# A change to a kernel

A Trainium2 kernel in Tile. Each change is traced through the code before it is run; then its result is given, and at the end why.

## The inputs

From the reference program:

~~~python
D_MODEL = 2048
BATCH = 1
SEQ = 512
DEPTH = 1
D_MIX = D_MODEL
WIDTH_A = D_MIX // 2
WIDTH_B = D_MIX - WIDTH_A
CHUNK = 128
HEADS_A = 8
DH_A = WIDTH_A // HEADS_A
HEADS_B = 16
DH_B = WIDTH_B // HEADS_B
Q_BLOCK = 128
EPS = 1e-6
SPLIT_SIZES = (WIDTH_A, WIDTH_A, WIDTH_A, WIDTH_B, WIDTH_B, WIDTH_B, WIDTH_B, HEADS_B)
D_IN = sum(SPLIT_SIZES)
kernel_name = "hybrid_gmlp_forgetting_attn_block"
_drawn_inputs = setup_inputs
def setup_inputs(seed: int = 0) -> dict:
    key = jax.random.key(seed)
    ks = jax.random.split(key, 16)
    f32 = jnp.float32
    nrm = lambda k, shape: jax.random.normal(k, shape, dtype=f32)
    row_scale = (1.0 / jnp.sqrt(jnp.arange(1, CHUNK + 1, dtype=f32)))[None, None, :, None]
    b_f = jnp.linspace(1.0, 5.0, HEADS_B, dtype=f32)[None, :] + 0.1 * nrm(ks[11], (DEPTH, HEADS_B))
    return {
        "x": nrm(ks[0], (BATCH, SEQ, D_MODEL)),
        "c": nrm(ks[1], (BATCH, D_MODEL)),
        "norm_g": 1.0 + 0.1 * nrm(ks[2], (DEPTH, D_MODEL)),
        "w_ada": nrm(ks[3], (DEPTH, D_MODEL, 3 * D_MODEL)) * D_MODEL ** -0.5,
        "b_ada": 0.01 * nrm(ks[4], (DEPTH, 3 * D_MODEL)),
        "w_in": nrm(ks[5], (DEPTH, D_MODEL, D_IN)) * D_MODEL ** -0.5,
        "ln_v_g": 1.0 + 0.1 * nrm(ks[6], (DEPTH, WIDTH_A)),
        "ln_v_b": 0.01 * nrm(ks[7], (DEPTH, WIDTH_A)),
        "w_s": nrm(ks[8], (DEPTH, HEADS_A, CHUNK, CHUNK)) * row_scale,
        "b_s": 1.0 + 0.1 * nrm(ks[9], (DEPTH, HEADS_A, CHUNK)),
        "b_f": b_f,
        "w_out": nrm(ks[10], (DEPTH, D_MIX, D_MODEL)) * D_MIX ** -0.5,
        "final_g": 1.0 + 0.1 * nrm(ks[12], (D_MODEL,)),
    }
def setup_inputs(seed=0):
    import zlib
    import numpy as np
    out = dict(_drawn_inputs(seed))
    spreads = {}
    factors = {'b_ada': 4.974, 'ln_v_b': 8.0}
    for name, (base, spread) in spreads.items():
        noise = np.random.default_rng([zlib.crc32(name.encode()), seed]).standard_normal(out[name].shape)
        drawn = base * np.exp(spread * noise) if base else spread * noise
        out[name] = __import__('jax').numpy.asarray(drawn.astype(out[name].dtype))
    for name, factor in factors.items():
        out[name] = (out[name] * factor).astype(out[name].dtype)
    return out
~~~

## The kernel

This version passes the check below. Lines that stand in the diff are not repeated here, as marked.

~~~python
from contextlib import ExitStack
import concourse.bass as bass
import concourse.tile as tile
from concourse import mybir
from concourse.masks import make_identity
from concourse._compat import with_exitstack
F32 = mybir.dt.float32
F32R = mybir.dt.float32r
BF16 = mybir.dt.bfloat16
AF = mybir.ActivationFunctionType
ALU = mybir.AluOpType
AX = mybir.AxisListType
P = 128
S = 512
D = 2048
KB = D // P
NT = S // P
EPS = 1e-6
NEG = -1.0e30
U0, V0, G0, Q0, K0, VB0, GB0, F0 = 0, 1024, 2048, 3072, 4096, 5120, 6144, 7168
@with_exitstack
def trunk_kernel(
    ctx: ExitStack,
    tc: tile.TileContext,
    x: bass.AP,
    c: bass.AP,
    norm_g: bass.AP,
    w_ada: bass.AP,
    b_ada: bass.AP,
    w_in: bass.AP,
    ln_g: bass.AP,
    ln_b: bass.AP,
    w_s: bass.AP,
    b_s: bass.AP,
    b_f: bass.AP,
    w_out: bass.AP,
    final_g: bass.AP,
    out: bass.AP,
):
    nc = tc.nc
    ada_r = w_ada[0].rearrange("(kb p) (s n) -> p kb s n", p=P, s=3)
    win_r = w_in[0].rearrange("(kb p) n -> p kb n", p=P)
    wout_r = w_out[0].rearrange("(kb p) n -> p kb n", p=P)
    const = ctx.enter_context(tc.tile_pool(name="const", bufs=1))
    act = ctx.enter_context(tc.tile_pool(name="act", bufs=KB))
    wp = ctx.enter_context(tc.tile_pool(name="wp", bufs=2))
    gp_ = ctx.enter_context(tc.tile_pool(name="gp", bufs=1))
    ps = ctx.enter_context(tc.tile_pool(name="ps", bufs=4, space=bass.MemoryType.PSUM))
    def bank(tag, name):
        return ps.tile([P, 512], F32, tag=tag, name=name)
    def split(hi, lo, src):
        nc.scalar.activation(hi, src, AF.Copy)
# ... lines 53 to 65 stand in the diff
    nhalf = const.tile([P, 1], F32, name="nhalf")
    nc.vector.memset(nhalf, -0.5)
    def rsqrt_of(dst, src, mult):
        nc.vector.tensor_scalar(dst, src, mult, EPS, ALU.mult, ALU.add)
        nc.gpsimd.tensor_tensor(dst, dst, nhalf[:, 0:1], ALU.pow)
# ... lines 71 to 89 stand in the diff
            for j in range(nk):
                k = k0 + j
                nc.tensor.matmul(pt, hi[:, j, cs], hh[k], start=(k == first), stop=False)
                nc.tensor.matmul(pt, hi[:, j, cs], hl[k], start=False, stop=False)
                nc.tensor.matmul(pt, lo[:, j, cs], hh[k], start=False, stop=(k == last))
    def mm_toks(banks, w, hi, lo, ah, al, ks, first, last):
        for t in range(NT):
            tsl = slice(t * P, (t + 1) * P)
            for j, k in enumerate(ks):
                o = banks[t][:, 0:w]
                nc.tensor.matmul(o, ah[k][:, tsl], hi[:, j, :], start=(k == first), stop=False)
                nc.tensor.matmul(o, al[k][:, tsl], hi[:, j, :], start=False, stop=False)
                nc.tensor.matmul(o, ah[k][:, tsl], lo[:, j, :], start=False, stop=(k == last))
    def col_group(segs, evs, name):
        nb = sum(w for _, w in segs) // P
        banks = [bank("mm", f"{name}_{b}") for b in range(nb)]
        nk = 8 // nb
# ... lines 107 to 114 stand in the diff
    nc.sync.dma_start(rows[0:16, :], c[0].rearrange("(a b) -> a b", b=P))
    nc.sync.dma_start(rows[16:32, :], norm_g[0].rearrange("(a b) -> a b", b=P))
    nc.sync.dma_start(rows[32:64, :], b_ada[0, 0 : 2 * D].rearrange("(a b) -> a b", b=P))
    nc.sync.dma_start(rows[64:72, :], ln_g[0].rearrange("(a b) -> a b", b=P))
    nc.sync.dma_start(rows[72:80, :], ln_b[0].rearrange("(a b) -> a b", b=P))
    xt = []
    for t in range(NT):
        xx = st.tile([P, D], F32, tag=f"x{t}", name=f"x{t}")
        nc.sync.dma_start(xx, x[0, t * P : (t + 1) * P, :])
        xt.append(xx)
    cols_p = bank("x", "cols_p")
    nc.tensor.transpose(cols_p[:, 0:80], rows, ident[0:80, 0:80])
    cols = const.tile([P, 80], F32, name="cols")
    nc.vector.tensor_copy(cols, cols_p[:, 0:80])
    cT, ngT, bshT, bscT, lngb = (cols[:, 16 * i : 16 * (i + 1)] for i in range(5))
    sc = const.tile([P, KB], F32, name="sc")
    nc.scalar.activation(sc, cT, AF.Exp, scale=-1.0)
    nc.vector.tensor_scalar(sc, sc, 1.0, None, ALU.add)
    nc.vector.reciprocal(sc, sc)
    nc.vector.tensor_tensor(sc, sc, cT, ALU.mult)
    b1 = const.tile([P, KB], F32, name="b1")
    nc.vector.tensor_scalar(b1, bscT, 1.0, None, ALU.add)
    gs = const.tile([P, KB], F32, name="gs")
    sh = const.tile([P, KB], F32, name="sh")
    accs = {}
    def ada_step(q, k0, nk, i):
        w = nk * P
        per = 512 // w
        if i == 0:
            accs[q] = st.tile([P, 2, 512], F32, name=f"acc{q}", tag="acc", bufs=2)
        a = accs[q][:, :, 0:w]
        ga = st.tile([P, per, 2, w], F32, tag="ada", name=f"ada{q}_{i}", bufs=4)
        for s in range(2):
            nc.sync.dma_start(
                ga[:, :, s, :], ada_r[:, i * per : (i + 1) * per, s, k0 * P : k0 * P + w]
            )
        for j in range(per):
            kk = i * per + j
            if kk == 0:
                nc.vector.tensor_scalar(a, ga[:, j], sc[:, 0:1], None, ALU.mult)
            else:
                nc.vector.scalar_tensor_tensor(
                    a, ga[:, j], sc[:, kk : kk + 1], a, ALU.mult, ALU.add
                )
    def ada_steps(q, k0, nk):
        return [lambda i=i: ada_step(q, k0, nk, i) for i in range(KB * nk // 4)]
    xT = []
    def make_h(q, k0, nk):
        mp = bank("x", f"mod{q}")
        for s in range(2):
            for j in range(nk):
                nc.tensor.matmul(
                    mp[:, s * nk + j : s * nk + j + 1], accs[q][:, s, j * P : (j + 1) * P],
                    ones[:, 0:1], start=True, stop=True,
                )
        ks = slice(k0, k0 + nk)
        nc.vector.tensor_tensor(sh[:, ks], mp[:, 0:nk], bshT[:, ks], ALU.add)
        nc.vector.tensor_tensor(gs[:, ks], mp[:, nk : 2 * nk], b1[:, ks], ALU.add)
        nc.vector.tensor_tensor(gs[:, ks], gs[:, ks], ngT[:, ks], ALU.mult)
        for k in range(k0, k0 + nk):
            hh[k] = act.tile([P, S], F32R, tag="hh", name=f"hh{k}")
            hl[k] = act.tile([P, S], F32R, tag="hl", name=f"hl{k}")
            nc.scalar.activation(
                hh[k], xT[k], AF.Identity, bias=sh[:, k : k + 1], scale=gs[:, k : k + 1]
            )
            nc.scalar.activation(
                xT[k], xT[k], AF.Identity, bias=sh[:, k : k + 1], scale=gs[:, k : k + 1]
            )
            nc.vector.tensor_tensor(hl[k], xT[k], hh[k].bitcast(F32), ALU.subtract)
    CH = [(0, 2), (2, 2), (4, 4), (8, 4), (12, 4)]
    for f in ada_steps(0, *CH[0]):
        f()
    ssq = st.tile([P, NT], F32, name="ssq")
    rstd = st.tile([P, NT], F32, name="rstd")
    for t in range(NT):
        junk = st.tile([P, D], BF16, name=f"junk{t}", tag="junk")
        nc.scalar.activation(junk, xt[t], AF.Square, accum_out=ssq[:, t : t + 1])
        rsqrt_of(rstd[:, t : t + 1], ssq[:, t : t + 1], 1.0 / D)
        nc.scalar.activation(xt[t], xt[t], AF.Copy, scale=rstd[:, t : t + 1])
    for kb in range(KB):
        tp = bank("mm" if kb % 2 else "x", f"xTp{kb}")
        for t in range(NT):
            nc.tensor.transpose(
                tp[:, t * P : (t + 1) * P], xt[t][:, kb * P : (kb + 1) * P], ident
            )
        xk = act.tile([P, S], F32, tag="y", name=f"xT{kb}")
        nc.scalar.activation(xk, tp, AF.Copy)
        xT.append(xk)
    make_h(0, *CH[0])
    SETS = [
        [([(U0, 512)], [0, 1, 2, 3]), ([(U0 + 512, 384)], [4, 5, 6])],
        [([(U0 + 896, 128), (G0, 384)], [7, 8, 9, 10]), ([(G0 + 384, 384)], [11, 12, 13])],
    ]
    spt = [st.tile([P, 4, 512], F32, tag=f"x{i}", name=f"sp{i}") for i in range(4)]
    sp = [spt[b // 4][:, b % 4, :] for b in range(14)]
    spilled = [False] * 14
    cur = {}
    held = None
    first = {}
    NQ = len(CH)
# ... lines 215 to 228 stand in the diff
        nw = 2 * nk
        per = -(-len(adas) // max(1, nw - 2))
        for si, sid in enumerate(order):
            grp = SETS[sid]
            if held != sid:
                cur[sid] = [
                    [bank("mm" if len(bl) == 4 else "x", f"s{q}_{b}") for b in bl] for _, bl in grp
                ]
                first[sid] = k0
                held = sid
            spill_now = si == 0 and q + 1 < NQ
# ... lines 240 to 246 stand in the diff
                    mm_cols(cur[sid][gi], hi, lo, kk, 2, first[sid], last)
            if last is None:
                continue
            for gi, (segs, bl) in enumerate(grp):
                for b, pt in zip(bl, cur[sid][gi]):
                    if not spilled[b]:
                        nc.scalar.activation(sp[b], pt, AF.Copy)
                        spilled[b] = True
                    else:
                        nc.vector.tensor_tensor(sp[b], pt, sp[b], ALU.add)
# ... lines 257 to 274 stand in the diff
    vs = pb.tile([P, NT, 4, P], F32R, name="vs")
    wsh = pb.tile([P, 8 * P], F32R, name="wsh")
    wsl = pb.tile([P, 8 * P], F32R, name="wsl")
    OFF = [0, 512, 896, 1152]
    sgb = {}
    def halves(e):
        return (slice(0, 64), slice(64, 128)) if e == 0 else (slice(64, 128), slice(0, 64))
    def evac_gb(b):
        def f(pt):
# ... lines 284 to 291 stand in the diff
    def evac_q(b):
        def f(pt):
            for e in range(2):
# ... lines 295 to 304 stand in the diff
    def evac_k(b):
        def f(pt):
            for e in range(2):
                i = 2 * (b % 2) + e
                a, o = halves(e)
                s1, s2 = KS[i]
                nc.scalar.activation(s1[a], pt[a], AF.Copy)
# ... lines 312 to 385 stand in the diff
        ft = pb.tile([P, NT, 16], F32, name="ft")
        fp = bank("x", "fp")
        for t in range(NT):
            nc.scalar.activation(ft[:, t, :], banks[t][:, 256:272], AF.Copy)
            nc.tensor.transpose(fp[0:16, t * P : (t + 1) * P], ft[:, t, :], ident)
        f1 = pb.tile([16, S], F32, name="f1", tag="p", bufs=2)
        f2 = pb.tile([16, S], F32, name="f2", tag="p", bufs=2)
        f3 = pb.tile([16, S], F32, name="f3", tag="th", bufs=2)
        f4 = pb.tile([16, S], F32, name="f4", tag="th", bufs=2)
        nc.vector.tensor_scalar(f1, fp[0:16, :], bfc[:, 0:1], None, ALU.add)
        nc.scalar.activation(f2, f1, AF.Abs)
        nc.scalar.activation(f2, f2, AF.Exp, scale=-1.0)
        nc.vector.tensor_scalar(f3, f2, 1.0, None, ALU.add)
        nc.scalar.activation(f4, f3, AF.Ln)
        nc.vector.scalar_tensor_tensor(f2, f3, -1.0, f2, ALU.add, ALU.subtract)
        nc.vector.reciprocal(f3, f3)
        nc.vector.tensor_tensor(f2, f2, f3, ALU.mult)
        nc.vector.tensor_tensor(f4, f2, f4, ALU.subtract)
        nc.vector.scalar_tensor_tensor(f4, f1, 0.0, f4, ALU.min, ALU.add)
        nc.vector.memset(f1, 1.0)
        nc.vector.tensor_tensor_scan(f3, f1, f4, 0.0, ALU.mult, ALU.add)
        split(fsplit[:, 0, :], fsplit[:, 1, :], f3)
    gate = gp_.tile([P, 4, 512], F32, name="gate")
    def gate_step(g, i):
        ga = wp.tile([P, 2, 512], F32, tag="raw", name=f"gate{g}_{i}", bufs=4)
        nc.sync.dma_start(ga, ada_r[:, 2 * i : 2 * i + 2, 2, g * 512 : (g + 1) * 512])
        for j in range(2):
            kk = 2 * i + j
            a = gate[:, g, :]
            if kk == 0:
                nc.vector.tensor_scalar(a, ga[:, j], sc[:, 0:1], None, ALU.mult)
            else:
                nc.vector.scalar_tensor_tensor(a, ga[:, j], sc[:, kk : kk + 1], a, ALU.mult, ALU.add)
    def gate_sum(g):
        gsl = slice(2 * D + g * 512, 2 * D + (g + 1) * 512)
        bg = pb.tile([P, 512], F32, name=f"bg{g}", tag="th", bufs=2)
        nc.sync.dma_start(bg, b_ada[:, gsl].broadcast_to([P, 512]))
        gp = bank("x", f"gp{g}")
        nc.tensor.matmul(gp, ones, gate[:, g, :], start=True, stop=True)
        nc.vector.tensor_tensor(gate[:, g, :], gp, bg, ALU.add)
    bias2 = gp_.tile([P, 8, P], F32, name="bias2")
    def spatial_weights():
        ws = wp.tile([P, 8, P], F32, tag="raw", name="ws", bufs=4)
        nc.sync.dma_start(ws, w_s[0].rearrange("h t s -> t h s"))
        nc.sync.dma_start(
            bias2.rearrange("p h t -> p (h t)"),
            b_s.rearrange("a h t -> a (h t)").broadcast_to([P, 8 * P]),
        )
        nc.gpsimd.affine_select(
            out=ws, in_=ws, pattern=[[0, 8], [-1, P]], compare_op=ALU.is_ge,
            fill=0.0, base=0, channel_multiplier=1,
        )
        for i in range(2):
            wt = bank("x", f"wsT{i}")
            for j in range(4):
                nc.tensor.transpose(wt[:, j * P : (j + 1) * P], ws[:, 4 * i + j, :], ident)
            sl = slice(i * 512, (i + 1) * 512)
            wt32 = pb.tile([P, 512], F32, name=f"wt32_{i}", tag="p", bufs=2)
            nc.scalar.activation(wt32, wt, AF.Copy)
            split(wsh[:, sl], wsl[:, sl], wt32)
            rp = bank("x", f"rsw{i}")
            nc.tensor.matmul(rp, ones, wt32, start=True, stop=True)
            for j in range(4):
                h = 4 * i + j
                nc.vector.scalar_tensor_tensor(
# ... lines 451 to 458 stand in the diff
            for g in range(4):
                for i in range(8):
                    fillers.append(lambda g=g, i=i: gate_step(g, i))
                fillers.append(lambda g=g: gate_sum(g))
# ... lines 463 to 491 stand in the diff
        banks = [bank("mm", f"va{g}_{t}") for t in range(NT)]
# ... lines 493 to 536 stand in the diff
        fillers.pop(0)()
    for g in range(4):
        gsl = slice(g * 512, (g + 1) * 512)
        banks = [bank("mm", f"wo{g}_{t}") for t in range(NT)]
        for ki in range(0, KB, 2):
# ... lines 542 to 547 stand in the diff
            rr = act.tile([P, S], F32, tag="y", name=f"r{g}_{t}")
            nc.vector.tensor_tensor(rr, banks[t], gate[:, g, :], ALU.mult)
            r[t][g] = rr
        for t in range(NT):
            rr = r[t][g]
# ... lines 553 to 559 stand in the diff
        s1 = pb.tile([P, 1], F32, name=f"sf{t}")
        nc.vector.reduce_sum(s1, ssf[:, t, :], AX.X)
        rsqrt_of(s1, s1, 1.0 / D)
        for g in range(4):
            nc.vector.tensor_scalar(r[t][g], r[t][g], s1[:, 0:1], None, ALU.mult)
            nc.sync.dma_start(out[0, t * P : (t + 1) * P, g * 512 : (g + 1) * 512], r[t][g])
_INS = ["x", "c", "norm_g", "w_ada", "b_ada", "w_in", "ln_v_g", "ln_v_b", "w_s", "b_s", "b_f", "w_out", "final_g"]
_OUTS = [((1, 512, 2048), "float32")]
def kernel(**inputs):
    import numpy as _np
    import concourse.bacc as _bacc
    import concourse.tile as _tile
    from concourse import mybir as _mybir
    from concourse.bass_utils import run_bass_kernel_spmd as _run
    nc = _bacc.Bacc("TRN2", target_bir_lowering=False, num_devices=1, dynamic_dma_scratch_size=1024)
    arrays, args = {}, []
    for name in _INS:
        a = _np.ascontiguousarray(inputs[name])
        arrays[f"in_{name}_dram"] = a
        args.append(nc.dram_tensor(f"in_{name}_dram", a.shape, _mybir.dt.from_np(a.dtype), kind="ExternalInput").ap())
    for i, (shape, dtype) in enumerate(_OUTS):
        dt = _mybir.dt.from_np(_np.dtype(dtype))
        args.append(nc.dram_tensor(f"out_{i}_dram", shape, dt, kind="ExternalOutput").ap())
    with _tile.TileContext(nc) as tc:
        trunk_kernel(tc, *args)
    r = _run(nc, [arrays], core_ids=[0])
    return r.results[0]["out_0_dram"]
~~~

## The check

Each version is built for the chip and then run in the instruction-level simulator with its race detector on. The run must end, and the outputs must be finite and agree with the reference within bounds. A version can fail by a data race, a semaphore race, a deadlock, NaN or inf, wrong values, a read of memory that it has not written, or a refusal by the build. The simulator fills memory that was never written with NaN and refuses most reads of bytes that still belong to an earlier tile. Tile gives a tile its slot at its first write; tiles of one tag take their slots in the order in which the code first writes them, while other ready work may be reordered; a deadlock over slots is found when the kernel is built. The race detector takes semaphore waits and drains, with what follows from them, as order. Queue order serves between TensorE's matmuls and transposes, except in the row-tile case below; on another engine it does not order a compute instruction's write after an earlier compute instruction's read, whatever the distance. It also counts as data races, when nothing orders them, two engines on one PSUM bank and 32-partition quadrant, reads included; two matmuls from different row tiles of one tiling mode into one bank and quadrant; and two Pool instructions in which different Q7 cores both read or both write the same 16 partitions, the cores being counted from each operand's start partition. A wait on an engine's compute instruction covers its earlier compute instructions. Most reads of SBUF or PSUM bytes last written under another tensor's name are refused, padding included.

## Change 1, to the kernel above

~~~diff
--- before.py
+++ after.py
@@ -53,13 +53,17 @@
         nc.vector.tensor_tensor(lo, src, hi.bitcast(F32), ALU.subtract)
     ident = const.tile([P, P], F32, name="ident")
     make_identity(nc, ident)
-    ident_b = const.tile([P, P], BF16, name="ident_b")
-    nc.vector.tensor_copy(ident_b, ident)
-    mask = const.tile([P, P], BF16, name="mask")
-    nc.gpsimd.memset(mask, 0.0)
+    cmask = const.tile([P, S], BF16, name="cmask")
+    cmaskT = const.tile([P, P], BF16, name="cmaskT")
+    nc.gpsimd.memset(cmask, 0.0)
+    nc.gpsimd.memset(cmaskT, 0.0)
     nc.gpsimd.affine_select(
-        out=mask, in_=mask, pattern=[[-1, P]], compare_op=ALU.is_ge,
-        fill=NEG, base=0, channel_multiplier=1,
+        out=cmask[:, S - P : S], in_=cmask[:, S - P : S], pattern=[[-1, P]],
+        compare_op=ALU.is_ge, fill=-NEG, base=0, channel_multiplier=1,
+    )
+    nc.gpsimd.affine_select(
+        out=cmaskT, in_=cmaskT, pattern=[[1, P]], compare_op=ALU.is_ge,
+        fill=-NEG, base=0, channel_multiplier=-1,
     )
     ones = const.tile([P, P], F32, name="ones")
     nc.vector.memset(ones, 1.0)
@@ -71,19 +75,27 @@
     hh = [None] * KB
     hl = [None] * KB
     fillers = []
-    def w_tile(segs, k0, nk, src=win_r, name=""):
+    slots = []
+    WPRI = 150
+    EPRI = 150
+    def w_tile(segs, k0, nk, src=win_r, name="", pri=WPRI):
         n = sum(w for _, w in segs)
-        raw = wp.tile([P, nk, n], F32, tag="raw", name=f"raw_{name}", bufs=4)
-        o = 0
-        for c0, w in segs:
-            nc.sync.dma_start(raw[:, :, o : o + w], src[:, k0 : k0 + nk, c0 : c0 + w])
-            o += w
-        hi = wp.tile([P, nk, n], F32R, tag="whi", name=f"whi_{name}")
-        lo = wp.tile([P, nk, n], F32R, tag="wlo", name=f"wlo_{name}")
-        split(hi, lo, raw)
+        with tc.high_priority(offset=pri):
+            raw = wp.tile([P, nk, n], F32, tag="raw", name=f"raw_{name}", bufs=4)
+            o = 0
+            for c0, w in segs:
+                nc.sync.dma_start(raw[:, :, o : o + w], src[:, k0 : k0 + nk, c0 : c0 + w])
+                o += w
+            hi = wp.tile([P, nk, n], F32R, tag="whi", name=f"whi_{name}")
+            lo = wp.tile([P, nk, n], F32R, tag="wlo", name=f"wlo_{name}")
+            split(hi, lo, raw)
+        return hi, lo
+    def tick():
+        if slots:
+            for f in slots.pop(0):
+                f()
         if fillers:
             fillers.pop(0)()
-        return hi, lo
     def mm_cols(banks, hi, lo, k0, nk, first, last):
         for b, pt in enumerate(banks):
             cs = slice(b * P, (b + 1) * P)
@@ -107,8 +119,10 @@
         for k in range(0, KB, nk):
             hi, lo = w_tile(segs, k, nk, name=f"{name}_{k}")
             mm_cols(banks, hi, lo, k, nk, 0, KB - 1)
-        for b in range(nb):
-            evs[b](banks[b])
+            tick()
+        with tc.high_priority(offset=EPRI):
+            for b in range(nb):
+                evs[b](banks[b])
     st_cm = tc.tile_pool(name="st", bufs=1)
     st = st_cm.__enter__()
     rows = st.tile([80, P], F32, name="rows")
@@ -215,14 +229,16 @@
     y = [None] * KB
     def silu2(dst, pt, pool, name):
         th = pool.tile([P, S], F32, name=f"th_{name}", tag="th", bufs=2)
-        nc.scalar.activation(th, pt, AF.Tanh, scale=0.5)
+        ta = nc.scalar.activation(th, pt, AF.Tanh, scale=0.5)
         nc.vector.scalar_tensor_tensor(dst, th, 1.0, pt, ALU.add, ALU.mult)
+        return ta
     def new_y(b):
         y[b] = act.tile([P, S], F32, tag="y", name=f"y{b}")
     def evac_g(b, pt, pool):
         sg = pool.tile([P, S], F32, name=f"sgA{b}", tag="sgB", bufs=3)
-        silu2(sg, pt, pool, f"a{b}")
+        ta = silu2(sg, pt, pool, f"a{b}")
         nc.vector.scalar_tensor_tensor(y[b], sg, 0.5, y[b], ALU.mult, ALU.mult)
+        return ta
     for q, (k0, nk) in enumerate(CH):
         adas = ada_steps(q + 1, *CH[q + 1]) if q + 1 < NQ else []
         order = [0, 1] if q % 2 == 0 else [1, 0]
@@ -240,7 +256,7 @@
             last = k0 + nk - 1 if (spill_now or q + 1 == NQ) else None
             for kk in range(k0, k0 + nk, 2):
                 for gi, (segs, bl) in enumerate(grp):
-                    hi, lo = w_tile(segs, kk, 2, name=f"st{q}_{sid}_{gi}_{kk}")
+                    hi, lo = w_tile(segs, kk, 2, name=f"st{q}_{sid}_{gi}_{kk}", pri=0)
                     for f in adas[:per]:
                         f()
                     adas = adas[per:]
@@ -257,18 +273,20 @@
                     if q + 1 == NQ:
                         if b < 8:
                             new_y(b)
-                            nc.scalar.activation(y[b], sp[b], AF.Gelu)
+                            last_act = nc.scalar.activation(y[b], sp[b], AF.Gelu)
                         else:
-                            evac_g(b - 8, sp[b], st)
+                            last_act = evac_g(b - 8, sp[b], st)
         if q + 1 < NQ:
             make_h(q + 1, *CH[q + 1])
     st_cm.__exit__(None, None, None)
+    with tc.issue_after(last_act.ins):
+        nc.scalar.preload_act_table_set("natural_log_exp_and_others")
     pb = ctx.enter_context(tc.tile_pool(name="pb", bufs=1))
     QS = [[pb.tile([P, S], F32R, tag="qstk", bufs=8, name=f"q{i}_{j}") for j in range(2)] for i in range(4)]
     KS = [[pb.tile([P, S], F32R, tag="kstk", bufs=8, name=f"k{i}_{j}") for j in range(2)] for i in range(4)]
     for i in range(4):
         a0 = 64 if i % 2 == 0 else 0
-        for s_, v in ((QS[i][1], -1.0), (KS[i][1], 1.0)):
+        for s_, v in ((QS[i][1], 1.0), (KS[i][1], -1.0)):
             nc.gpsimd.memset(s_.bitcast(F32), 0.0)
             nc.gpsimd.memset(s_[a0 : a0 + 6, :].bitcast(F32), v)
     fsplit = pb.tile([16, 2, S], F32R, name="fsplit")
@@ -284,8 +302,8 @@
             sg = pb.tile([P, S], F32, name=f"sgB{b}", tag="sgB", bufs=3)
             th = pb.tile([P, S], F32, name=f"thB{b}", tag="th", bufs=2)
             nc.scalar.activation(th, pt, AF.Exp, scale=-1.0)
-            nc.vector.tensor_scalar(th, th, 1.0, None, ALU.add)
-            nc.vector.reciprocal(th, th)
+            nc.scalar.activation(th, th, AF.Ln, bias=1.0)
+            nc.scalar.activation(th, th, AF.Exp, scale=-1.0)
             nc.vector.tensor_tensor(sg, th, pt, ALU.mult)
             sgb[b] = sg
         return f
@@ -295,10 +313,10 @@
                 i = 2 * (b % 2) + e
                 a, o = halves(e)
                 s1, s2 = QS[i]
-                nc.scalar.activation(s2[a], pt[a], AF.Copy, scale=0.125)
-                nc.scalar.activation(s1[a], pt[a], AF.Copy, scale=0.125)
+                nc.scalar.activation(s2[a], pt[a], AF.Copy, scale=-0.125)
+                nc.scalar.activation(s1[a], pt[a], AF.Copy, scale=-0.125)
                 nc.vector.scalar_tensor_tensor(
-                    s1[o], pt[a], 0.125, s2[a].bitcast(F32), ALU.mult, ALU.subtract
+                    s1[o], pt[a], -0.125, s2[a].bitcast(F32), ALU.mult, ALU.subtract
                 )
                 nc.gpsimd.memset(s2[o.start : o.start + 2, :].bitcast(F32), 0.0)
         return f
@@ -312,74 +330,96 @@
                 nc.scalar.activation(s1[o], pt[a], AF.Copy)
                 nc.vector.tensor_tensor(s2[a], pt[a], s1[a].bitcast(F32), ALU.subtract)
         return f
-    def score_pair(u, p):
-        nm = pb.tile([P, 8], F32, name=f"nm{u}_{p}", tag="nm", bufs=2)
-        rs = pb.tile([P, 8], F32, name=f"rs{u}_{p}", tag="rs", bufs=2)
-        for e in range(2):
-            i = 2 * p + e
+    def attention_slots(u):
+        nms, rss, lts = {}, {}, {}
+        ptt = {}
+        def score_head(i):
+            p, e = divmod(i, 2)
+            if e == 0:
+                nms[p] = pb.tile([P, 8], F32, name=f"nm{u}_{p}", tag="nm", bufs=2)
+                rss[p] = pb.tile([P, 8], F32, name=f"rs{u}_{p}", tag="rs", bufs=2)
+            nm, rs = nms[p], rss[p]
             q1, q2 = QS[i]
             k1, k2 = KS[i]
             for t in range(NT):
                 n = (t + 1) * P
                 tsl = slice(t * P, n)
-                cx = 4 * e + t
+                cx = slice(4 * e + t, 4 * e + t + 1)
                 s_ = bank("x", f"s{u}_{i}_{t}")
                 nc.tensor.matmul(s_[:, 0:n], q1[:, tsl], k1[:, 0:n], start=True, stop=False)
-                nc.tensor.matmul(s_[:, 0:n], q2[:, tsl], k2[:, 0:n], start=False, stop=False)
-                nc.tensor.matmul(s_[:, tsl], ident_b, mask, start=False, stop=True)
-                nc.vector.reduce_max(nm[:, cx : cx + 1], s_[:, 0:n], AX.X, negate=True)
-                jk = pb.tile([P, S], BF16, name=f"j{u}_{i}_{t}", tag="jk", bufs=1)
+                nc.tensor.matmul(s_[:, 0:n], q2[:, tsl], k2[:, 0:n], start=False, stop=True)
+                nc.vector.tensor_tensor_reduce(
+                    out=s_[:, 0:n], in0=s_[:, 0:n], in1=cmask[:, S - n : S], scale=1.0,
+                    scalar=3.0e38, op0=ALU.add, op1=ALU.min, accum_out=nm[:, cx],
+                )
                 nc.scalar.activation(
-                    jk[:, 0:n], s_[:, 0:n], AF.Exp, bias=nm[:, cx : cx + 1],
-                    accum_out=rs[:, cx : cx + 1],
+                    s_[:, 0:n], s_[:, 0:n], AF.Exp, bias=nm[:, cx], scale=-1.0,
+                    accum_out=rs[:, cx],
                 )
-        nc.scalar.activation(rs, rs, AF.Ln)
-        nc.vector.tensor_tensor(nm, nm, rs, ALU.subtract)
-        lp = bank("x", f"lse{u}_{p}")
-        nc.tensor.transpose(lp[0:8, 0:P], nm, ident)
-        lt = pb.tile([8, 2, P], F32R, name=f"lt{u}_{p}", tag="lt", bufs=2)
-        split(lt[:, 0, :], lt[:, 1, :], lp[0:8, 0:P])
-        for e in range(2):
-            _, o = halves(e)
-            s2 = QS[2 * p + e][1]
-            for r_ in range(2):
-                nc.sync.dma_start(
-                    s2[o.start + r_ : o.start + r_ + 1, :].bitcast(F32),
-                    lt[4 * e : 4 * e + 4, r_, :].bitcast(F32),
-                )
-    def value_head(u, i):
-        h = 4 * u + i
-        b = 2 * u + i // 2
-        e = i % 2
-        q1, q2 = QS[i]
-        k1, k2 = KS[i]
-        pth = pb.tile([P, 1280], F32R, name=f"pth{h}", tag="pth")
-        ptl = pb.tile([P, 1280], F32R, name=f"ptl{h}", tag="ptl")
-        for j in range(NT):
-            n = S - j * P
-            ssl = slice(j * P, (j + 1) * P)
-            t_ = bank("x", f"t{h}_{j}")
-            nc.tensor.matmul(t_[:, 0:n], k1[:, ssl], q1[:, j * P : S], start=True, stop=False)
-            nc.tensor.matmul(t_[:, 0:n], k2[:, ssl], q2[:, j * P : S], start=False, stop=False)
-            nc.tensor.matmul(t_[:, 0:P], mask, ident_b, start=False, stop=True)
-            pr = pb.tile([P, S], F32, name=f"p{h}_{j}", tag="p", bufs=2)
-            nc.scalar.activation(pr[:, 0:n], t_[:, 0:n], AF.Exp)
-            osl = slice(OFF[j], OFF[j] + n)
-            split(pth[:, osl], ptl[:, osl], pr[:, 0:n])
-        op = bank("x", f"o{h}")
-        for buf in (pth, ptl):
+        def lse(p):
+            nm, rs = nms[p], rss[p]
+            nc.scalar.activation(rs, rs, AF.Ln)
+            nc.vector.tensor_tensor(nm, nm, rs, ALU.subtract)
+            lp = bank("x", f"lse{u}_{p}")
+            nc.tensor.transpose(lp[0:8, 0:P], nm, ident)
+            lt = pb.tile([8, 2, P], F32R, name=f"lt{u}_{p}", tag="lt", bufs=2)
+            split(lt[:, 0, :], lt[:, 1, :], lp[0:8, 0:P])
+            for e in range(2):
+                _, o = halves(e)
+                s2 = QS[2 * p + e][1]
+                for r_ in range(2):
+                    nc.sync.dma_start(
+                        s2[o.start + r_ : o.start + r_ + 1, :].bitcast(F32),
+                        lt[4 * e : 4 * e + 4, r_, :].bitcast(F32),
+                    )
+        def probs(i):
+            h = 4 * u + i
+            q1, q2 = QS[i]
+            k1, k2 = KS[i]
+            pth = pb.tile([P, 1280], F32R, name=f"pth{h}", tag="pth")
+            ptl = pb.tile([P, 1280], F32R, name=f"ptl{h}", tag="ptl")
+            ptt[i] = (pth, ptl)
             for j in range(NT):
-                nc.tensor.matmul(
-                    op[:, j * P : S], vs[:, j, i, :], buf[:, OFF[j] : OFF[j] + S - j * P],
-                    start=(buf is pth and j == 0), stop=(buf is ptl and j == NT - 1),
-                )
-        a, o = halves(e)
-        if e == 0:
-            new_y(8 + b)
-        tm = pb.tile([P, S], F32, name=f"tm{h}", tag="th", bufs=2)
-        nc.scalar.activation(tm[a], op[o], AF.Copy)
-        nc.vector.tensor_tensor(tm[a], op[a], tm[a], ALU.add)
-        nc.vector.tensor_tensor(y[8 + b][a], tm[a], sgb[b][a], ALU.mult)
+                n = S - j * P
+                ssl = slice(j * P, (j + 1) * P)
+                t_ = bank("x", f"t{h}_{j}")
+                nc.tensor.matmul(t_[:, 0:n], k1[:, ssl], q1[:, j * P : S], start=True, stop=False)
+                nc.tensor.matmul(t_[:, 0:n], k2[:, ssl], q2[:, j * P : S], start=False, stop=True)
+                nc.vector.tensor_tensor(t_[:, 0:P], t_[:, 0:P], cmaskT, ALU.add)
+                pr = pb.tile([P, S], F32, name=f"p{h}_{j}", tag="p", bufs=2)
+                nc.scalar.activation(pr[:, 0:n], t_[:, 0:n], AF.Exp, scale=-1.0)
+                osl = slice(OFF[j], OFF[j] + n)
+                split(pth[:, osl], ptl[:, osl], pr[:, 0:n])
+        def values(i):
+            h = 4 * u + i
+            b = 2 * u + i // 2
+            e = i % 2
+            pth, ptl = ptt[i]
+            op = bank("x", f"o{h}")
+            for buf in (pth, ptl):
+                for j in range(NT):
+                    nc.tensor.matmul(
+                        op[:, j * P : S], vs[:, j, i, :], buf[:, OFF[j] : OFF[j] + S - j * P],
+                        start=(buf is pth and j == 0), stop=(buf is ptl and j == NT - 1),
+                    )
+            a, o = halves(e)
+            if e == 0:
+                new_y(8 + b)
+            tm = pb.tile([P, S], F32, name=f"tm{h}", tag="th", bufs=2)
+            nc.scalar.activation(tm[a], op[o], AF.Copy)
+            nc.vector.tensor_tensor(tm[a], op[a], tm[a], ALU.add)
+            nc.vector.tensor_tensor(y[8 + b][a], tm[a], sgb[b][a], ALU.mult)
+        c_ = lambda f, *a: (lambda: f(*a))
+        return [
+            [c_(score_head, 0), c_(score_head, 1)],
+            [c_(lse, 0), c_(score_head, 2)],
+            [c_(score_head, 3)],
+            [c_(lse, 1), c_(probs, 0)],
+            [c_(values, 0), c_(probs, 1)],
+            [c_(values, 1), c_(probs, 2)],
+            [c_(values, 2), c_(probs, 3)],
+            [c_(values, 3)],
+        ]
     def forget(banks):
         bfc = pb.tile([16, 1], F32, name="bfc")
         nc.sync.dma_start(bfc, b_f.rearrange("a h -> h a"))
@@ -451,8 +491,27 @@
                     bias2[:, h, :], rp[:, j * P : (j + 1) * P], lngb[:, 8 + h : 9 + h],
                     bias2[:, h, :], ALU.mult, ALU.add,
                 )
+    def v_group(u):
+        c0 = u * 256
+        banks = [bank("mm", f"vb{u}_{t}") for t in range(NT)]
+        segs, nk = ([(VB0 + c0, 256)], 4) if u else ([(VB0, 256), (F0, 16)], 2)
+        w = sum(z for _, z in segs)
+        for k in range(0, KB, nk):
+            hi, lo = w_tile(segs, k, nk, name=f"vb{u}_{k}")
+            mm_toks(banks, w, hi, lo, hh, hl, list(range(k, k + nk)), 0, KB - 1)
+            tick()
+        with tc.high_priority(offset=EPRI):
+            for t in range(NT):
+                src = banks[t][:, 0:256].rearrange("p (i d) -> p i d", d=64)
+                for e in range(2):
+                    a, o = halves(e)
+                    split(vs[:, t, e::2, a], vs[:, t, e::2, o], src[:, e::2, :])
+        if u == 0:
+            forget(banks)
     for u in range(4):
         c0 = u * 256
+        if u == 0:
+            v_group(0)
         if u == 1:
             fillers.append(spatial_weights)
         if u == 2:
@@ -463,29 +522,15 @@
         col_group([(GB0 + c0, 256)], [evac_gb(2 * u), evac_gb(2 * u + 1)], f"gb{u}")
         col_group([(Q0 + c0, 256)], [evac_q(2 * u), evac_q(2 * u + 1)], f"q{u}")
         col_group([(K0 + c0, 256)], [evac_k(2 * u), evac_k(2 * u + 1)], f"k{u}")
-        banks = [bank("mm", f"vb{u}_{t}") for t in range(NT)]
-        segs, nk = ([(VB0 + c0, 256)], 4) if u else ([(VB0, 256), (F0, 16)], 2)
-        w = sum(z for _, z in segs)
-        for k in range(0, KB, nk):
-            hi, lo = w_tile(segs, k, nk, name=f"vb{u}_{k}")
-            mm_toks(banks, w, hi, lo, hh, hl, list(range(k, k + nk)), 0, KB - 1)
-        for t in range(NT):
-            src = banks[t][:, 0:256].rearrange("p (i d) -> p i d", d=64)
-            for e in range(2):
-                a, o = halves(e)
-                split(vs[:, t, e::2, a], vs[:, t, e::2, o], src[:, e::2, :])
-        if u == 0:
-            forget(banks)
         for i in range(4):
             a0 = 64 if i % 2 == 0 else 0
             h = 4 * u + i
             fs = fsplit[h : h + 1, :, :].bitcast(F32)
             nc.sync.dma_start(QS[i][1][a0 + 2 : a0 + 4, :].bitcast(F32), fs)
             nc.sync.dma_start(KS[i][1][a0 + 4 : a0 + 6, :].bitcast(F32), fs)
-        score_pair(u, 0)
-        score_pair(u, 1)
-        for i in range(4):
-            value_head(u, i)
+        if u:
+            v_group(u)
+        slots.extend(attention_slots(u))
     va = [[pb.tile([P, 512], F32, tag="qstk", bufs=8, name=f"va{t}_{g}") for g in range(2)] for t in range(NT)]
     vst = [pb.tile([P, 2, 6], F32, name=f"vst{t}") for t in range(NT)]
     for g in range(2):
@@ -493,44 +538,68 @@
         for k in range(0, KB, 2):
             hi, lo = w_tile([(V0 + g * 512, 512)], k, 2, name=f"va{g}_{k}")
             mm_toks(banks, 512, hi, lo, hh, hl, [k, k + 1], 0, KB - 1)
+            tick()
         for t in range(NT):
             nc.scalar.activation(va[t][g], banks[t], AF.Gelu)
             nc.vector.bn_stats(vst[t][:, g, :], va[t][g])
+    mvs, rvs = [], []
     for t in range(NT):
         mv = pb.tile([P, 2], F32, name=f"mv{t}")
         nc.vector.bn_aggr(mv, vst[t].rearrange("p a b -> p (a b)"))
         rs_ = pb.tile([P, 1], F32, name=f"rsv{t}")
         rsqrt_of(rs_, mv[:, 1:2], 1.0)
-        for g in range(2):
+        mvs.append(mv)
+        rvs.append(rs_)
+    vhl = {}
+    def norm_half(g):
+        for t in range(NT):
             v = va[t][g]
-            nc.vector.tensor_scalar(v, v, mv[:, 0:1], rs_[:, 0:1], ALU.subtract, ALU.mult)
+            nc.vector.tensor_scalar(v, v, mvs[t][:, 0:1], rvs[t][:, 0:1], ALU.subtract, ALU.mult)
             vh = pb.tile([P, 512], F32R, name=f"vh{t}_{g}", tag="kstk", bufs=8)
             vl = pb.tile([P, 512], F32R, name=f"vl{t}_{g}", tag="kstk", bufs=8)
             split(vh, vl, v)
-            mx = bank("x", f"mix{t}_{g}")
-            for j in range(4):
-                h = 4 * g + j
-                hs = slice(h * P, (h + 1) * P)
-                js = slice(j * P, (j + 1) * P)
-                nc.tensor.matmul(mx[:, js], vh[:, js], wsh[:, hs], start=True, stop=False)
-                nc.tensor.matmul(mx[:, js], vh[:, js], wsl[:, hs], start=False, stop=False)
-                nc.tensor.matmul(mx[:, js], vl[:, js], wsh[:, hs], start=False, stop=True)
-            mt = pb.tile([P, 512], F32, name=f"mt{t}_{g}", tag="p", bufs=2)
-            for j in range(4):
-                h = 4 * g + j
-                js = slice(j * P, (j + 1) * P)
-                nc.vector.scalar_tensor_tensor(
-                    mt[:, js], mx[:, js], lngb[:, h : h + 1], bias2[:, h, :], ALU.mult, ALU.add
-                )
-                yb = y[h][:, t * P : (t + 1) * P]
-                nc.vector.tensor_tensor(yb, yb, mt[:, js], ALU.mult)
-    col_group([(G0 + 768, 256)], [lambda pt: evac_g(6, pt, pb), lambda pt: evac_g(7, pt, pb)], "ga")
-    KO = list(range(8, 16)) + list(range(8))
+            vhl[t, g] = (vh, vl)
+    def mix_head(h):
+        g, j = divmod(h, 4)
+        hs = slice(h * P, (h + 1) * P)
+        js = slice(j * P, (j + 1) * P)
+        mx = bank("x", f"mix{h}")
+        for t in range(NT):
+            vh, vl = vhl[t, g]
+            o = mx[:, t * P : (t + 1) * P]
+            nc.tensor.matmul(o, vh[:, js], wsh[:, hs], start=True, stop=False)
+            nc.tensor.matmul(o, vh[:, js], wsl[:, hs], start=False, stop=False)
+            nc.tensor.matmul(o, vl[:, js], wsh[:, hs], start=False, stop=True)
+        mt = pb.tile([P, 512], F32, name=f"mt{h}", tag="p", bufs=2)
+        b2 = bias2[:, h, :]
+        nc.vector.scalar_tensor_tensor(
+            mt.rearrange("p (n t) -> p n t", n=NT), mx.rearrange("p (n t) -> p n t", n=NT),
+            lngb[:, h : h + 1],
+            bass.AP(tensor=b2.tensor, offset=b2.offset, ap=[b2.ap[0], [0, NT], b2.ap[1]]),
+            ALU.mult, ALU.add,
+        )
+        nc.vector.tensor_tensor(y[h], y[h], mt, ALU.mult)
     yh, yl = [None] * KB, [None] * KB
-    for k in KO:
+    def split_y(k):
         yh[k] = act.tile([P, S], F32R, tag="hh", name=f"yh{k}")
         yl[k] = act.tile([P, S], F32R, tag="hl", name=f"yl{k}")
         split(yh[k], yl[k], y[k])
+    norm_half(0)
+    c_ = lambda f, *a: (lambda: f(*a))
+    slots.extend([
+        [],
+        [c_(mix_head, 0), c_(mix_head, 1)],
+        [c_(mix_head, 2), c_(mix_head, 3)],
+        [c_(norm_half, 1)],
+        [c_(split_y, 0), c_(split_y, 1)],
+        [c_(mix_head, 4), c_(mix_head, 5), c_(split_y, 2), c_(split_y, 3)],
+        [c_(mix_head, 6), c_(mix_head, 7), c_(split_y, 4), c_(split_y, 5)],
+        [c_(split_y, 6), c_(split_y, 7)],
+    ])
+    col_group([(G0 + 768, 256)], [lambda pt: evac_g(6, pt, pb), lambda pt: evac_g(7, pt, pb)], "ga")
+    KO = list(range(8, 16)) + list(range(8))
+    for k in KO[:8]:
+        split_y(k)
     ssf = pb.tile([P, NT, 4], F32, name="ssf")
     r = [[None] * 4 for _ in range(NT)]
     while fillers:
@@ -542,6 +611,7 @@
             k = KO[ki]
             hi, lo = w_tile([(g * 512, 512)], k, 2, src=wout_r, name=f"wo{g}_{k}")
             mm_toks(banks, 512, hi, lo, yh, yl, [k, k + 1], KO[0], KO[-1])
+            tick()
         fg = pb.tile([P, 512], F32, name=f"fg{g}", tag="qstk", bufs=8)
         nc.sync.dma_start(fg, final_g[gsl].rearrange("(a n) -> a n", a=1).broadcast_to([P, 512]))
         for t in range(NT):
@@ -553,7 +623,7 @@
             xr = pb.tile([P, 512], F32, name=f"xr{g}_{t}", tag="kstk", bufs=8)
             nc.sync.dma_start(xr, x[0, t * P : (t + 1) * P, gsl])
             nc.vector.tensor_tensor(rr, rr, xr, ALU.add)
-            jk = pb.tile([P, 512], BF16, name=f"jo{g}_{t}", tag="jk", bufs=1)
+            jk = pb.tile([P, 512], F32, name=f"jo{g}_{t}", tag="p", bufs=2)
             nc.scalar.activation(jk, rr, AF.Square, accum_out=ssf[:, t, g : g + 1])
             nc.vector.tensor_tensor(rr, rr, fg, ALU.mult)
     for t in range(NT):
~~~

### Trace

1. Hunks in order.
- Masks: `ident_b` and `mask` go; `cmask` [128,512] and `cmaskT` [128,128], BF16, arrive.
- `w_tile` gains `high_priority`, and filler popping moves into `tick()`, which also pops `slots`.
- `col_group` ticks per weight tile and evacuates at high priority.
- `silu2`/`evac_g` return an instruction; a table preload follows `last_act`.
- QS/KS constants and the Q scale flip sign.
- `evac_gb` uses Exp, Ln, Exp.
- Attention becomes 8 slots per u, run inside the next u's groups (tags nm, rs, lt, pth, ptl, p, th, sgB, y; banks x).
- `v_group` moves first for u=0, last otherwise.
- Mixing is per head; `split_y` is staged; `jo` moves to tag p.

2. Masks. `cmask` is zeroed whole, then columns 384..511 keep p-col>=0 and are filled with +1e30 elsewhere. Score tile t reads `cmask[:, S-n:S]`: t=0 takes 384..511, t=1 takes 256..511, t=3 takes all. The last 128 columns meet the diagonal block each time. `cmaskT` keeps col-p>=0, that is query >= key, as `t_[:, 0:P]` has keys on partitions. Every byte read is written by Pool under its own name.

3. Do the signs agree? Q is scaled by -0.125, and `s1[o]` holds -0.125·pt minus `s2[a]`, the correct residual. The extra rows are: Q rows 0-1 hold -lse against K = -1, giving +lse; Q rows 2-3 hold F_t against -1, giving -F_t; Q rows 4-5 are 1 against K's F_s, giving +F_s. The total is -(score + F_t - F_s - lse). `op1=min` from 3e38 gives nm = -max, and Exp with scale=-1 and bias=nm gives exp(score-max). Masked entries give exp(-1e30)=0. After `lse`, nm - ln(rs) = -lse as before. `probs` applies scale=-1 too. Finite and equal to the old result.

4. Operand legality. `tensor_tensor_reduce` has one PSUM input and one SBUF input, and an fp32 PSUM output. The Trainium skill's PSUM page allows one tensor input from PSUM and 4-byte writes. The in-place Exp on `s_` is an fp32 ScalarE write to PSUM. Its next user begins with `start=True`, so hidden written-bits do not matter. `t_[:, 0:P]` is changed by DVE after `stop=True`, then read by ACT; Tile orders these by bank.

5. `evac_gb`: exp(-ln(1+exp(-x))) is the sigmoid. The gate input is moderate, so exp(-x) stays finite and `th` is written whole before each in-place pass.

6. Tick counts. `col_group` with 256 columns has nb=2, nk=4, hence k=0,4,8,12 and 4 ticks. `v_group(u)` for u>=1 gives 4. In u=1, the gb ticks run slots 1-4 (scores, lse, probs(0)) and the q ticks run slots 5-8 (values 0..3, probs 1..3). `evac_q` rewrites QS only after `values(3)`; KS and `vs` are rewritten later still. So the in-place tiles keep u=0's data long enough, and Tile supplies the WAR waits.

7. Does sgB (bufs=3) lock? `evac_gb(3)` comes after gb's tick 4, while sgB0 and sgB1 are live and sgB2 takes the third slot. sgB3 needs sgB0 released, which needs `values(0)` and `values(1)`, both later in the code. Do these need anything from sgB3? Bank mm for gb1_1 stays held, but q1 needs only the other two of 4. Tag th has two slots: thB3 is held until the sgB3 product, thB2 frees at once, and tm0 then tm1 pass through that slot. `probs` uses p, pth, ptl, and x banks, none held by sgB3. y8 is in tag y with xT slots free. The later work is ready and may go ahead; no cycle. u=2: sgB4 takes a slot freed by u=0's values, and sgB5 waits on sgB2 in the same manner.

8. Slot order inside attention: score 0,1; lse 0, score 2; score 3; lse 1, probs 0. Each lse DMA comes after both heads of its pair were scored with zero rows. nm and rs have 2 buffers for 2 pairs, all 8 columns being written before the transpose. pth with one buffer: `values(0)` precedes `probs(1)` in its slot, likewise to `values(2)`, `probs(3)`. The F rows go in after `evac_k` and before the slots are queued; `forget` has written `fsplit` first because `v_group(0)` leads.

9. End of attention. u=3's 8 slots run in va g=0's 8 ticks. `va0_0` (tag qstk) is first written after them, so QS is free. `norm_half(0)` takes the 8 kstk buffers from KS, free likewise.

10. Fillers: 36 from u=2; ticks are 16+16+16 through va, so they drain. `spatial_weights` runs at u=1, before any mix. ws in tag raw keeps code order.

11. Do `mvs` tiles share one buffer? They are untagged with bufs=1 and now live together. `vst`, built the same way with distinct `name`s, has four tiles live at once in the kernel that passes, so distinct names give distinct slots.

12. Mixing: ga's 4 ticks give nothing, mix 0-1, mix 2-3, `norm_half(1)`. The second 8 kstk tiles need g=0's vh/vl, last read by mix 3, already issued. `mix_head` places token block t at columns 128t; each three-matmul group closes before the next start in that bank. bias2 is viewed as partition step, [0,4], [1,128], and y[h] is [feature, token], so the product matches the old one.

13. Output: `split_y(8..15)` is issued before wo0. wo0 ticks after ki=0 give split 0,1; ki=2 mix 4,5 and split 2,3; ki=4 mix 6,7 and split 4,5; ki=6 split 6,7. ki=8 first needs yh[0]. y6 and y7 have both factors by then, the product being order-free. hh/hl slots are reused only after ga's reads. r tiles in tag y follow all splits; xr follows mix 7.

14. Space: the masks grow by 768 bytes per partition and jk's 1 KiB disappears; `mvs` and `rvs` add no new names. Growth is negative.

15. Table preload: `last_act` is set for every b in the last q, by Gelu or the returned Tanh. The Trainium skill does not say how the preload call behaves; it writes no tensor.

16. Weighing: the riskiest access is sgB3's write over sgB0, closed by `values(0)` and `values(1)` depending on nothing it holds. Residual risk is in the builder's handling of that wait and of the new calls. The forecast is a pass.

Verdict before the run: it passes the check (chance of passing: 80 in 100).

### Result

The version passed the check.

## Why change 1 passed

A near version was refused by the build:

~~~text
ValueError: Not enough space for pool "pb" with 80.09375 kb per partition, max_allocated=0 in MemoryType.SB. There was 79.25 kb per partition left
  Pool allocated at kernel.py:278
  line 652, in kernel: trunk_kernel(tc, *args)
~~~

From that version to this one:

~~~diff
--- before.py
+++ after.py
@@ -54,9 +54,15 @@
     ident = const.tile([P, P], F32, name="ident")
     make_identity(nc, ident)
-    cmask = const.tile([P, S], F32, name="cmask")
+    cmask = const.tile([P, S], BF16, name="cmask")
+    cmaskT = const.tile([P, P], BF16, name="cmaskT")
     nc.gpsimd.memset(cmask, 0.0)
+    nc.gpsimd.memset(cmaskT, 0.0)
     nc.gpsimd.affine_select(
         out=cmask[:, S - P : S], in_=cmask[:, S - P : S], pattern=[[-1, P]],
         compare_op=ALU.is_ge, fill=-NEG, base=0, channel_multiplier=1,
+    )
+    nc.gpsimd.affine_select(
+        out=cmaskT, in_=cmaskT, pattern=[[1, P]], compare_op=ALU.is_ge,
+        fill=-NEG, base=0, channel_multiplier=-1,
     )
     ones = const.tile([P, P], F32, name="ones")
@@ -347,7 +353,6 @@
                     scalar=3.0e38, op0=ALU.add, op1=ALU.min, accum_out=nm[:, cx],
                 )
-                jk = pb.tile([P, S], BF16, name=f"j{u}_{i}_{t}", tag="jk", bufs=1)
                 nc.scalar.activation(
-                    jk[:, 0:n], s_[:, 0:n], AF.Exp, bias=nm[:, cx], scale=-1.0,
+                    s_[:, 0:n], s_[:, 0:n], AF.Exp, bias=nm[:, cx], scale=-1.0,
                     accum_out=rs[:, cx],
                 )
@@ -381,10 +386,7 @@
                 nc.tensor.matmul(t_[:, 0:n], k1[:, ssl], q1[:, j * P : S], start=True, stop=False)
                 nc.tensor.matmul(t_[:, 0:n], k2[:, ssl], q2[:, j * P : S], start=False, stop=True)
+                nc.vector.tensor_tensor(t_[:, 0:P], t_[:, 0:P], cmaskT, ALU.add)
                 pr = pb.tile([P, S], F32, name=f"p{h}_{j}", tag="p", bufs=2)
                 nc.scalar.activation(pr[:, 0:n], t_[:, 0:n], AF.Exp, scale=-1.0)
-                nc.gpsimd.affine_select(
-                    out=pr[:, 0:P], in_=pr[:, 0:P], pattern=[[1, P]], compare_op=ALU.is_ge,
-                    fill=0.0, base=0, channel_multiplier=-1,
-                )
                 osl = slice(OFF[j], OFF[j] + n)
                 split(pth[:, osl], ptl[:, osl], pr[:, 0:n])
@@ -622,5 +624,5 @@
             nc.sync.dma_start(xr, x[0, t * P : (t + 1) * P, gsl])
             nc.vector.tensor_tensor(rr, rr, xr, ALU.add)
-            jk = pb.tile([P, 512], BF16, name=f"jo{g}_{t}", tag="jk", bufs=1)
+            jk = pb.tile([P, 512], F32, name=f"jo{g}_{t}", tag="p", bufs=2)
             nc.scalar.activation(jk, rr, AF.Square, accum_out=ssf[:, t, g : g + 1])
             nc.vector.tensor_tensor(rr, rr, fg, ALU.mult)
~~~

The tight place is per-partition space. The near version's build stopped because pool `pb` wanted 80.09375 KiB and 79.25 were left, 0.84375 KiB short.

Two edits close that. Tag `jk` held one [128,512] BF16 slot, 1,024 bytes. The score Exp now writes back into `s_[:, 0:n]` in PSUM, and `jo` goes to `tag="p", bufs=2`, whose slots already hold 512 F32 values. With both users gone, `pb` needs 79.09375 KiB. `cmask` in BF16 drops from 2,048 to 1,024 bytes; `cmaskT` adds 256, so `const` gives back 768 bytes and 80.0 KiB are left. The margin is 0.90625 KiB.

Dropping `jk` alone would have fitted, with 79.09375 against 79.25. The mask edit alone would not, with 80.09375 against 80.0 (neither run).

Against the kernel before the change, `const` grows by 768 bytes (512 to 1,280) and `pb` loses 1,024.

The rule, that a pool must fit in what the earlier ones leave, comes from the message; the sizes come from the code.

The trace in hindsight. The forecast was right. Step 14 decided it: "the masks grow by 768 bytes per partition and jk's 1 KiB disappears" recounts as 1,280 − 512 = 768 against 1,024, a net fall of 256 bytes from a kernel that fitted. No step's verdict is false here, but step 14's "Growth is negative" holds only while `pb` is open: while `st` is open, `const` is 768 bytes larger and `jk`, a tag of `pb`, offsets nothing; the build's success settles that period. Step 5's "The gate input is moderate" was a guess about values, and step 15 rests partly on the undescribed preload call. The pass settles, for the build and the simulator, step 16's doubt about the wait on `sgB0` and the new calls; it does not settle them for the chip.

To carry over. When a change widens a constant or removes a scratch tile, add up the bytes per pool and per tag: a tag's slot disappears only when its last user leaves it, and reusing another tag costs nothing only if the tile fits that slot.
